# A change to a kernel

A Trainium2 kernel in raw Bass for eight cores. Each change is traced through the code before it is run; then its result is given, and at the end why.

## The inputs

From the reference program:

~~~python
D_MODEL = 1024
BATCH = 16
SEQ = 2048
DEPTH = 1
DEC_BATCH = 128
DEC_SEQ = 8
PAST_LEN = 16384
PAGE_SIZE = 128
N_HEADS = 8
QK_NOPE = 64
QK_ROPE = 32
QK_HEAD = QK_NOPE + QK_ROPE
V_HEAD = 64
Q_LORA = 384
KV_LORA = 256
ROPE_THETA = 10000.0
ATTN_SCALE = QK_HEAD ** -0.5
Q_BLOCK = 128
CONV_DIM = 512
CONV_WIDTH = 3
D_FF = int(math.ceil(8 * D_MODEL / 3 / 256)) * 256
ALPHA = (2.0 * DEPTH) ** 0.25
BETA = (8.0 * DEPTH) ** -0.25
LN_EPS = 1e-5
RMS_EPS = 1e-6
SPLITS = [Q_LORA, Q_LORA + KV_LORA, Q_LORA + KV_LORA + QK_ROPE, Q_LORA + KV_LORA + QK_ROPE + 3 * CONV_DIM]
N_IN = SPLITS[-1] + 2 * D_MODEL
def setup_inputs(seed: int = 0) -> dict:
    key = jax.random.key(seed)
    ks = jax.random.split(key, 32)
    n_pages = PAST_LEN // PAGE_SIZE
    n_pool = -(-5 * DEC_BATCH * n_pages // 4)
    L = DEPTH
    def nrm(k, shape, scale):
        return jax.random.normal(k, shape, jnp.float32) * scale
    page_table = jax.random.permutation(ks[5], n_pool)[:DEC_BATCH * n_pages].reshape(DEC_BATCH, n_pages).astype(jnp.int32)
    return {
        'x_prompt': nrm(ks[0], (BATCH, SEQ, D_MODEL), 1.0),
        'x_sample': nrm(ks[1], (DEC_BATCH, DEC_SEQ, D_MODEL), 1.0),
        'cache_kv_latent': nrm(ks[2], (L, n_pool, PAGE_SIZE, KV_LORA), 1.0),
        'cache_k_rope': nrm(ks[3], (L, n_pool, PAGE_SIZE, QK_ROPE), 1.0),
        'state_conv': nrm(ks[4], (L, DEC_BATCH, CONV_WIDTH - 1, CONV_DIM), 1.0),
        'page_table': page_table,
        'c_prompt': nrm(ks[6], (BATCH, D_MODEL), 1.0),
        'c_sample': nrm(ks[7], (DEC_BATCH, D_MODEL), 1.0),
        'w_ada': nrm(ks[8], (L, D_MODEL, 6 * D_MODEL), 0.5 * D_MODEL ** -0.5),
        'b_ada': nrm(ks[9], (L, 6 * D_MODEL), 0.01),
        'w_in': nrm(ks[10], (L, D_MODEL, N_IN), D_MODEL ** -0.5),
        'q_norm_g': 1.0 + nrm(ks[11], (L, Q_LORA), 0.01),
        'kv_norm_g': 1.0 + nrm(ks[12], (L, KV_LORA), 0.01),
        'w_uq': nrm(ks[13], (L, Q_LORA, N_HEADS * QK_HEAD), Q_LORA ** -0.5),
        'w_ukv': nrm(ks[14], (L, KV_LORA, N_HEADS, QK_NOPE + V_HEAD), KV_LORA ** -0.5),
        'w_oa': nrm(ks[15], (L, N_HEADS * V_HEAD, D_MODEL), BETA * (N_HEADS * V_HEAD) ** -0.5),
        'conv_w': nrm(ks[16], (L, CONV_WIDTH, CONV_DIM), CONV_WIDTH ** -0.5),
        'w_oc': nrm(ks[17], (L, CONV_DIM, D_MODEL), BETA * CONV_DIM ** -0.5),
        'w_o': nrm(ks[18], (L, D_MODEL, D_MODEL), BETA * D_MODEL ** -0.5),
        'ln1_g': 1.0 + nrm(ks[19], (L, D_MODEL), 0.01),
        'ln1_b': nrm(ks[20], (L, D_MODEL), 0.01),
        'w_ff1': nrm(ks[21], (L, D_MODEL, D_FF), D_MODEL ** -0.5),
        'w_ff3': nrm(ks[22], (L, D_MODEL, D_FF), D_MODEL ** -0.5),
        'w_ff2': nrm(ks[23], (L, D_FF, D_MODEL), BETA * D_FF ** -0.5),
        'ln2_g': 1.0 + nrm(ks[24], (L, D_MODEL), 0.01),
        'ln2_b': nrm(ks[25], (L, D_MODEL), 0.01),
    }
~~~

## The kernel

This version passes the check below. Parts that the changes do not touch are left out, as marked.

~~~python
import numpy as np
import ml_dtypes
from contextlib import ExitStack
import concourse.bass as bass
import concourse.mybir as mybir
from concourse.bass_utils import run_bass_kernel_spmd
F32 = mybir.dt.float32
BF16 = mybir.dt.bfloat16
I32 = mybir.dt.int32
AF = mybir.ActivationFunctionType
ALU = mybir.AluOpType
AX = mybir.AxisListType
D = 1024
NH = 8
# ... lines 15 to 19 left out
NIN = 4256
# ... lines 21 to 25 left out
PB, SB, T = 2, 16, 8
# ... lines 27 to 34 left out
NV = PB + SB
TS = 4
SW = 128 * TS
NFC = DFF // 128
NFG = NFC // 2
# ... lines 40 to 42 left out
NH2 = 3
NWR = 3
WNAMES = (("w_ada", D, 6 * D), ("w_in", D, NIN), ("w_uq", QL, NH * QKH), ("w_ukv", KVL, NH * 128), ("w_oa", NH * VH, D),
          ("w_oc", CD, D), ("w_o", D, D), ("w_ff1", D, DFF), ("w_ff3", D, DFF), ("w_ff2", DFF, D))
def build(SEQ, NPG, NPOOL):
    NST = SEQ // SW
    NS = PB * NST
# ... lines 50 to 65 left out
    wd = {n: din(n, [a, b]) for n, a, b in WNAMES}
    bada_d = din("b_ada", [1, 6 * D]); badaf_d = din("b_adaf", [128, 16])
# ... lines 68 to 77 left out
    cbT_d = dtmp("cbT_d", [NS + 1, 128, 4, SW], BF16)
    w13_d = dtmp("w13_d", [NFG, 128, 2, 8, 256], BF16); adap_d = dtmp("adap_d", [PB, 4 * D], F32); adas_d = dtmp("adas_d", [SB, T, 4 * D], F32)
    base = (nc.sbuf_base + 191) // 64 * 64
    mark = {"at": base}
    def sb(name, shape, dt=F32):
        off = mark["at"]
        n = 1
        for s in shape[1:]:
            n *= s
        mark["at"] = off + (n * (2 if dt == BF16 else 4) + 31) // 32 * 32
        assert mark["at"] <= nc.sbuf_usable_end, (name, mark["at"])
        return nc.alloc_sbuf_tensor_at("sb_" + name, list(shape), dt, offset=off)
    def sem(name):
        return es.enter_context(nc.semaphore(name))
# ... lines 92 to 127 left out
    w1_begin = mark["at"]
# ... lines 129 to 133 left out
    cb2 = sb("cb2", [128, 4, SW], BF16)
    assert mark["at"] <= w1_begin
    mark["at"] = c_end
    wada = sb("wada", [128, 8, 2 * D], BF16); cTf = sb("cTf", [128, 8, NV])
    assert mark["at"] <= c_end + NXB * TOK * LAT * 2 + 8192 + 1024 + 4096
    mark["at"] = w1_begin
    w_in1 = sb("w_in1", [128, 8, GATE0], BF16); w_uq = sb("w_uq", [128, 3, NH * QKH], BF16)
    hT = [sb(f"hT{i}", [128, 8, SW], BF16) for i in range(2)]; xr = [sb(f"xr{i}", [128, SW]) for i in range(NXR)]
    Z = sb("Z", [128, TS, CONV0])
    nb_begin = mark["at"]
    nb = sb("nb", [128, TS, KR0], BF16); nT = sb("nT", [128, 5, SW], BF16)
    krt = sb("krt", [128, TS, QKR]); krb = sb("krb", [128, TS, QKR], BF16)
    rt1 = [sb(f"rt1_{i}", [128, NH, QKR]) for i in range(2)]; rt2 = [sb(f"rt2_{i}", [128, NH, QKR]) for i in range(2)]
    qb = [sb(f"qb{i}", [128, NH, QKH], BF16) for i in range(2)]; qTp = sb("qTp", [QKH, NH, SW], BF16)
    ks_begin = mark["at"]
    Kst = sb("Kst", [QKN, NH, SW], BF16); krS = sb("krS", [QKR, 1, SW], BF16)
    vs_begin = mark["at"]
    Vst = sb("Vst", [128, NH, TS, VH + 1], BF16)
    u_begin = mark["at"]
    U = sb("U", [128, 4, 2 + SW])
    cg_begin = mark["at"]
    cg = [sb(f"cg{i}", [128, SW]) for i in range(2)]; cvt = [sb(f"cvt{i}", [128, SW]) for i in range(2)]; cbT = sb("cbT", [128, 4, SW], BF16)
    p_end = mark["at"]
    mark["at"] = vs_begin
    Us = sb("Us", [128, 4, SB, 2 + T])
    mark["at"] = nb_begin
    wukT = sb("wukT", [64, NH, KVL], BF16)
    mark["at"] = cg_begin
# ... lines 162 to 168 stand in the diff
    w_g = sb("w_g", [128, 8, 2 * D], BF16); w_oa = sb("w_oa", [128, 4, D], BF16); w_oc = sb("w_oc", [128, 4, D], BF16)
    tg_begin = mark["at"]
    TG = sb("TG", [128, 2, SW])
    mark["at"] = att_end
    wq = [sb(f"wq{i}", [128, 8, D], BF16) for i in range(2)]; badat = sb("badat", [NV, 4 * D])
    assert mark["at"] <= tg_begin
# ... lines 175 to 181 stand in the diff
    assert mark["at"] <= kv_begin - 1024
    mark["at"] = kv_begin
# ... lines 184 to 195 stand in the diff
    more_aT(att_end)
    mark["at"] = att_end
    w_f2 = sb("w_f2", [128, NFC, D], BF16); g2bc = sb("g2bc", [128, D])
    more_aT(nc.sbuf_usable_end)
    mark["at"] = b_begin
# ... lines 201 to 213 stand in the diff
    bank_out = [sem(f"bank_out{i}") for i in range(8)]
    ps_full = sem("ps_full")
    ring_at, small_at, small = [0], [0], [6, 7]
    n_full = [0]
# ... lines 218 to 229 left out
    def full(*k):
        return ps_full, filled_at[k]
    def freed(*k):
        return bank_out[bank_of[k]], freed_at[k]
    const_ld, c_ld, w1_ld, wada_ld, bada_ld = (sem(n) for n in ("const_ld", "c_ld", "w1_ld", "wada_ld", "bada_ld")); wq_ld = [sem("wq_ld0"), sem("wq_ld1")]
    ada_st = sem("ada_st"); c_silu = sem("c_silu"); adaf_rdy = sem("adaf_rdy")
    x_ld = [sem(f"x_ld{i}") for i in range(NXR)]
    hs_rdy, h_rdy, hT_st = sem("hs_rdy"), sem("h_rdy"), sem("hT_st")
    sq_rdy, sd_rdy, rinv_rdy, nb_rdy, ckv_rdy, lat_st = (sem(n) for n in ("sq_rdy", "sd_rdy", "rinv_rdy", "nb_rdy", "ckv_rdy", "lat_st"))
    krt_rdy, krb_rdy, kr_st = sem("krt_rdy"), sem("krb_rdy"), sem("kr_st")
    qnope_rdy, qr_rdy = sem("qnope_rdy"), sem("qr_rdy")
    cg_rdy, cb_st, cvo_st, us_ld, us_rdy, cvo_rdy = (sem(n) for n in ("cg_rdy", "cb_st", "cvo_st", "us_ld", "us_rdy", "cvo_rdy"))
    k_st, v_st, q_st, q_ld = sem("k_st"), sem("v_st"), sem("q_st"), [sem("q_ld0"), sem("q_ld1")]; k_ld = [sem(f"k_ld{i}") for i in range(NH)]; v_ld = [sem(f"v_ld{i}") for i in range(NH)]
    kv_ones, qrz_zero, qrz_act, qrz_dve, eps_rdy = sem("kv_ones"), sem("qrz_zero"), sem("qrz_act"), sem("qrz_dve"), sem("eps_rdy")
    nm_rdy, pv_done, o_rdy, oT_st = sem("nm_rdy"), sem("pv_done"), sem("o_rdy"), sem("oT_st")
# ... lines 245 to 251 stand in the diff
    g2_ld, ln2_ld, g1_ld = sem("g2_ld"), sem("ln2_ld"), sem("g1_ld")
    silu_rdy, mv2_rdy, lsd2_rdy, nmr2_rdy, xh2_rdy, y_rdy = (sem(n) for n in ("silu_rdy", "mv2_rdy", "lsd2_rdy", "nmr2_rdy", "xh2_rdy", "y_rdy"))
    y_st = [sem(f"y_st{i}") for i in range(NR)]; xr_ld = [sem(f"xr_ld{i}") for i in range(NR)]
    dve_step, act_step = sem("dve_step"), sem("act_step")
# ... lines 256 to 272 left out
    def chunks_of(si):
        return [(t, d) for t in range(TS) for d in range(si + 1)]
# ... lines 275 to 278 left out
    order = [b * NST + q for b in range(PB) for q in range(NST, 0, -1)]
    place = {p: i for i, p in enumerate(order)}
    heads = [(p, hh) for p in order for hh in range(NH)]
    blks = [(j, i) for j, (p, hh) in enumerate(heads) for i in range(len(blocks_of((p - 1) % NST)))]
    def last_block(j):
        return len(blocks_of((heads[j][0] - 1) % NST)) - 1
    blk_no = {ji: k for k, ji in enumerate(blks)}
    def pv_val(p, hh):
        j = place[p] * NH + hh
        return blk_no[j, last_block(j)] + 1
    def chunks_at(j, i):
        if j + 2 >= len(heads):
            return []
        cs, n = chunks_of((heads[j + 2][0] - 1) % NST), last_block(j) + 1
        return [(t, d) for c, (t, d) in enumerate(cs) if c * n // len(cs) == i]
# ... lines 294 to 297 left out
    def page_unit(i):
        return (i // (NU + 1)) * NU + i % (NU + 1) - 1
    def unit_of_page(n):
        return (n // NU) * (NU + 1) + n % NU + 1
# ... lines 302 to 308 stand in the diff
            y += 1
            while k < h0 + (h1 - h0) * y // n_yield:
                third(k)
                k += 1
        assert y == n_yield and k == h1, (y, n_yield)
    def group_a(a):
        return a // NST if a < NS else PB
    NROW = NS * TS + 1
    MERGES = [p - 1 for p in order] + [NS]
# ... lines 318 to 323 stand in the diff
        i = place[heads[blks[k][0]][0]]
        if i == 0:
            return []
        a, k0, k1 = MERGES[i - 1], step0[i] + (20 if i == 1 else 4), step0[i + 1]
# ... lines 328 to 332 left out
    def row_at(a, c):
        t = (c - 10) // 3
        return (a + 1) * TS + t if c >= 10 and c % 3 == 1 and t < TS and (a + 1) * TS + t < NROW else None
    def turned_after(a, t):
        return [n for n in ((a + 1) * TS + i for i in ((0, 1), (2,), (3,), ())[t]) if n < NROW]
    def w_use(a, g):
# ... lines 339 to 346 stand in the diff
    def pe_program(h):
        def open1(*k):
            if k[0] in SMALL:
                b = small[small_at[0] % len(small)]
# ... lines 351 to 375 left out
        def mm(o, lhs, rhs, KC):
            for kc in range(KC):
                m = h.matmul(o, lhs(kc), rhs(kc), start=kc == 0, stop=kc == KC - 1)
            return m
        def proj(p):
# ... lines 381 to 411 left out
            if p:
                yield
                h.wait_ge(*freed("nT", p, nt - 1))
# ... lines 415 to 434 left out
            else:
                h.wait_ge(*freed("nT", 0, 0))
# ... lines 437 to 457 left out
        def rowmax(j, t, d):
            p, hh = heads[j]
            if t == 0 and d == 0:
                if hh == 0:
                    h.wait_ge(q_ld[place[p] % 2], 16 * (place[p] // 2 + 1))
                if place[p] % NST == 0:
                    h.wait_ge(k_ld[hh], 16 * (place[p] // NST + 1))
# ... lines 465 to 472 left out
        def maxrow(j):
            h.wait_ge(nm_rdy, j + 1)
            open1("mr", j)
            o = bank_bf("mr", j)
            for t in range(TS):
                m = h.transpose(o[QKH:QKH + 2, t * 128:(t + 1) * 128], nm[j % 2][:, t, :], ident[:])
            filled(m)
        def scores(k):
# ... lines 481 to 485 left out
            if i == 0:
                h.wait_ge(*freed("mr", j))
# ... lines 488 to 494 left out
        def values(k):
            j, i = blks[k]
            p, hh = heads[j]
            k0 = 4 * ((p - 1) % NST)
            if i == 0:
                h.wait_ge(v_ld[hh], 16 * (place[p] // NST + 1))
                if j:
                    h.wait_ge(o_rdy, j)
            h.wait_ge(*freed("st", k))
            for kt, q0, off in blocks_of((p - 1) % NST)[i]:
# ... lines 505 to 507 left out
            m.then_inc(pv_done, 1)
        def out_transposes(p):
            h.wait_ge(o_rdy, (place[p] + 1) * NH)
            open2("oT", p)
            o = dbl_bf("oT", p)
# ... lines 513 to 516 left out
        def gate_rows(i):
            h.wait_ge(wq_ld[i % 2], 16 * 8 * (i // 2 + 1))
            o = open2("at", i)
            for c in range(2):
# ... lines 521 to 533 stand in the diff
                    j, i = blks[k]
                    scores(k)
                    for t, d in chunks_at(j, i):
                        rowmax(j + 2, t, d)
                    if i == maxrow_at(j) and j + 1 < len(heads):
                        maxrow(j + 1)
# ... lines 540 to 545 left out
                if k >= 3 and blks[k - 3] == ((j3 := blks[k - 3][0]), last_block(j3)) and heads[j3][1] == NH - 1:
                    out_transposes(heads[j3][0])
                if k < len(blks):
                    yield
            out_transposes(order[-1])
        def sample_queries():
            h.wait_ge(*freed("qb", 0, 0))
            h.wait_ge(*freed("wuk", 1))
            for kc in range(2):
                o = open2("qa", kc)
                for hh in range(NH):
# ... lines 557 to 580 left out
        def sample_scores(i):
            pr, k = unit(i)
            if k == 0:
                if i == 0:
                    h.wait_ge(*freed("qa", 1))
                    h.wait_ge(qrz_act, 2)
                    h.wait_ge(qrz_dve, 2)
                    h.wait_ge(*freed("krT", 0))
# ... lines 589 to 597 left out
            for a in range(2):
                for kc in range(2):
                    h.wait_ge(*freed("xt", i, a, kc))
            h.wait_ge(*freed("xr", i))
# ... lines 602 to 611 left out
        def sample_weights(i):
            pr, k = unit(i)
            h.wait_ge(*freed("s", i))
# ... lines 615 to 619 left out
        def sample_values(i):
            pr, k = unit(i)
            o = open1("pv", i)
            h.wait_ge(*freed("pt", i))
# ... lines 624 to 636 left out
        def sample_out():
            h.wait_ge(*freed("ol", NPAIR - 1))
            h.wait_ge(wk_ld, 16 * 2)
            o = open1("of")
            for hh in range(NH):
                for kc in range(2):
                    m = h.matmul(o[(hh % 2) * 64:(hh % 2) * 64 + 64, (hh // 2) * 128:(hh // 2) * 128 + 128], w_kv2[:, kc, hh * 128 + QKN:(hh + 1) * 128], OLT[:, kc, hh, :],
                                 start=kc == 0, stop=kc == 1, skip_group_check=True)
            filled(m)
        def merge(a, mc, part):
# ... lines 647 to 653 stand in the diff
                o = open1("g", a, mc, part)
# ... lines 655 to 660 stand in the diff
                    h.wait_ge(*freed("oT", a + 1))
            o = open2("yy", a, mc)
            mm(o[:, 0:n], lambda kc: w_oa[:, kc, cc], lambda kc: oT[:, kc, 0:n], 4)
            filled(mm(o[:, 512:512 + n], lambda kc: w_oc[:, kc, cc], lambda kc: cb2[:, kc, 0:n], 4))
        def h2_transposes(n):
            h.wait_ge(h2_rdy, n + 1)
            open1("h2T", n)
            o = bank_bf("h2T", n)
            for j in range(8):
                m = h.transpose(o[:, j * 128:(j + 1) * 128], h2[n % NH2][:, j * 128:(j + 1) * 128], ident[:])
            filled(m)
        def out_row(n):
            a, t = rows_of(n)
            if n == 0:
                h.wait_ge(wo_ld, 16 * 8)
            if t == 0:
# ... lines 677 to 683 stand in the diff
            for t in range(tiles_a(a)):
                h.wait_ge(*freed("h2T", a * TS + t))
            for c in range(NFC):
                i, v = w_use(a, c // 2)
                if c % 2 == 0:
                    h.wait_ge(fw_ld[i], 16 * v)
                o = open2("ff", a, c)
                for f in range(2):
                    m = mm(o[:, f * 512:f * 512 + n], lambda kc: w_slot[i][:, f, kc, (c % 2) * 128:(c % 2) * 128 + 128], lambda kc: h2Tb[:, kc, 0:n], 8)
# ... lines 693 to 695 left out
        def ffn_down(a):
            if a == 0:
                h.wait_ge(f2_ld, 16 * 11)
            for t in range(tiles_a(a)):
                o = open2("f2", a, t)
                for c in range(2):
                    for k in range(NFC):
                        if t == 0 and c == 0:
                            h.wait_ge(*freed("ff", a, k))
                        m = h.matmul(o[:, c * 512:(c + 1) * 512], aT[k][:, t * 128:(t + 1) * 128], w_f2[:, k, c * 512:(c + 1) * 512], start=k == 0, stop=k == NFC - 1)
# ... lines 706 to 716 left out
        for kc in range(2):
# ... lines 718 to 722 left out
        for _ in proj(0):
# ... lines 724 to 758 left out
    def act_program(h):
# ... lines 760 to 764 left out
        def out(ins, *k):
            ins.then_inc(freed(*k)[0], 1)
            past.append(freed(*k))
        def after(n=2):
            if len(past) >= n:
                h.wait_ge(*past[-n])
        def modulate(p, kc):
            b = (p - 1) // NST
            c = 8 * p + kc
            if kc == 0:
                if p > 1:
                    h.wait_ge(*full("b", p - 2, 3))
                    h.wait_ge(hT_st, 16 * (p - 1))
# ... lines 778 to 781 left out
        def proj(p):
# ... lines 783 to 803 left out
            def gate(j):
                h.wait_ge(*full("cv", p, j))
                if j >= 2:
                    h.wait_ge(*freed("cv", p, j - 2))
                elif p:
                    h.wait_ge(*freed("cv", p - 1, j + 2))
# ... lines 810 to 831 left out
            if p:
# ... lines 833 to 835 left out
                h.wait_ge(k_st, 16 * 9 * (p - 1))
# ... lines 837 to 842 left out
                h.wait_ge(v_st, 16 * (p - 1))
# ... lines 844 to 849 left out
                yield
            for i, (what, t) in enumerate(second_half(nt)):
                if i in yields_at(nt):
                    yield
                    ahead()
                if what == "uq":
                    if t >= 2:
                        h.wait_ge(*full("qb", p, t - 2))
                    elif p:
# ... lines 859 to 863 left out
                elif what == "cv":
# ... lines 865 to 867 left out
            yield
        def maxrow(j):
            p, hh = heads[j]
            h.wait_ge(*full("mr", j))
            if place[p] > 1 and hh == 0:
                h.wait_ge(pv_done, pv_val(order[place[p] - 2], NH - 1))
# ... lines 874 to 880 stand in the diff
                blk = blocks_of((heads[j][0] - 1) % NST)[i]
                w = 1024 if len(blk) > 1 else 256
                h.wait_ge(*full("st", k))
                if k >= 3:
                    h.wait_ge(pv_done, k - 2)
                after()
                src = dbl("st", k) if len(blk) > 1 else bank("st", k)
                out(h.activation(out=PTb[k % 3][:, 0:w], in_=src[:, 0:w], func=AF.Exp, scale=SCALE), "st", k)
                if i == maxrow_at(j) and j + 1 < len(heads):
                    maxrow(j + 1)
                for part in parts_at(k):
                    merge(*part)
                yield
# ... lines 894 to 927 left out
        for _ in proj(0):
            pass
        h.wait_ge(qrz_zero, 1)
        h.wait_ge(*freed("qb", 0, 0))
# ... lines 932 to 934 left out
        for kc in range(8):
# ... lines 936 to 956 left out
        def h2_out(n):
            t = n % TS
            h.wait_ge(*full("h2T", n))
# ... lines 960 to 980 left out
        for a in range(NS + 2):
            nt = tiles_a(a - 1) if a else 0
            for c in range(NFC):
# ... lines 984 to 987 left out
                if a <= NS:
                    n = 128 * tiles_a(a)
                    h.wait_ge(*full("ff", a, c))
                    if c >= 2:
                        h.wait_ge(*freed("ff", a, c - 2))
                    elif a:
                        h.wait_ge(*freed("ff", a - 1, NFC - 2 + c))
# ... lines 995 to 1006 left out
    def dve_program(h):
# ... lines 1008 to 1012 left out
        def out(ins, *k):
            ins.then_inc(freed(*k)[0], 1)
            past.append(freed(*k))
        def after(n=2):
# ... lines 1017 to 1026 left out
        def proj(p):
# ... lines 1028 to 1030 left out
            for t in range(nt):
                if p and t == 0:
                    h.wait_ge(nb_rdy, tile0(p))
                    h.wait_ge(lat_st, 16 * p)
# ... lines 1035 to 1045 left out
            if p:
                h.wait_ge(kr_st, 16 * p)
# ... lines 1048 to 1081 left out
            if p:
                yield
                h.wait_ge(k_st, 16 * 9 * (p - 1))
# ... lines 1085 to 1125 left out
            def conv_out(j):
                if p and j == 0:
                    h.wait_ge(cb_st, 16 * p)
# ... lines 1129 to 1131 left out
            for i, (what, t) in enumerate(second_half(nt)):
# ... lines 1133 to 1138 left out
                elif what == "qb":
                    h.wait_ge(*full("qb", p, t))
                    if p > 1 and t == 0:
                        h.wait_ge(q_st, 16 * (p - 1))
# ... lines 1143 to 1152 left out
                if what == "cv" and (p == 0 or (p - 1) % NST == NST - 1):
                    if p > NST:
                        h.wait_ge(cvo_st, 16 * ((p - 1) // NST + 1))
# ... lines 1156 to 1169 left out
        def maxrow(j):
            if j >= 2:
                h.wait_ge(*full("mr", j - 2))
            m, x, g = nmx[j % 2], mx[j % 2], nm[j % 2]
            si = (heads[j][0] - 1) % NST
            if si >= 1:
                after(1)
                up(h.tensor_reduce(out=m[:, :], in_=x[:, :, 0:si + 1], axis=AX.X, op=ALU.max, negate=True))
            after(1)
            up(copy(g[:, :, 0], m[:, :]))
            after(1)
            up(h.tensor_tensor(out=g[:, :, 1], in0=m[:, :], in1=g[:, :, 0], op=ALU.subtract), nm_rdy)
        def normalise_head(j):
            p, hh = heads[j]
            a = acc[:, 0:TS * 65].rearrange("p (t e) -> p t e", e=65)
            h.wait_ge(pv_done, pv_val(p, hh))
            after()
            up(h.reciprocal(out=rl[hh % 2][:], in_=a[:, :, 64:65]))
            if place[p] and hh == 0:
                h.wait_ge(*full("oT", order[place[p] - 1]))
            after(1)
            up(mul(O[:, :, hh * VH:(hh + 1) * VH], a[:, :, 0:VH], rl[hh % 2][:].to_broadcast([128, TS, VH])), o_rdy)
        def out_copy(p):
            h.wait_ge(*full("oT", p))
            if place[p]:
                h.wait_ge(*full("yy", order[place[p] - 1] - 1, 7))
# ... lines 1196 to 1208 stand in the diff
                    for t, d in chunks_at(j, i):
                        rowmax(j + 2, t, d)
                    if i == last_block(j) and j + 2 < len(heads):
                        maxrow(j + 2)
# ... lines 1213 to 1216 left out
                if k >= 3 and blks[k - 3] == ((j3 := blks[k - 3][0]), last_block(j3)) and heads[j3][1] == NH - 1:
                    out_copy(heads[j3][0])
                if k >= 2 and blks[k - 2] == ((j2 := blks[k - 2][0]), last_block(j2)):
                    normalise_head(j2)
                if k < len(blks):
                    yield
            out_copy(order[-1])
        def gate_rows(i):
            h.wait_ge(*full("at", i))
            if i == 0:
                h.wait_ge(bada_ld, 16)
# ... lines 1228 to 1230 left out
            src, b = dbl("at", i)[0:NV], badat[:, i * D:(i + 1) * D]
            if i == 2:
                out(h.scalar_tensor_tensor(out=adst[:], in0=src, scalar=1.0, in1=b, op0=ALU.add, op1=ALU.add), "at", i)
            else:
                out(add(adst[:], src, b), "at", i)
        def merge(a, mc, part):
# ... lines 1237 to 1240 left out
            h.wait_ge(*freed("g", a, mc, 0))
            h.wait_ge(*freed("g", a, mc, 1))
# ... lines 1243 to 1246 left out
            if c >= 2:
                h.wait_ge(mT_st[c % 2], 16 * (c // 2))
# ... lines 1249 to 1324 left out
        for kc in range(2):
# ... lines 1326 to 1329 left out
        for kc in range(8):
# ... lines 1331 to 1337 left out
        for _ in proj(0):
# ... lines 1339 to 1343 left out
        for kc in range(2):
# ... lines 1345 to 1386 left out
        def residual(n):
            r = R[n % NR]
            h.wait_ge(h2_rdy, n + 1)
# ... lines 1390 to 1408 left out
        for mc in range(8):
            for part in range(3):
                merge(LAST, mc, part)
            if mc == 0:
                h.wait_ge(*full("of"))
# ... lines 1414 to 1425 left out
        for i in range(2):
            h.wait_ge(mT_st[i], 16 * (m_no(NS, 7) // 2))
# ... lines 1428 to 1458 left out
    def pool_program(h):
# ... lines 1460 to 1464 left out
        for kc in range(8):
            h.dma_start(out=wada[:, kc, :], in_=wd["w_ada"][kc * 128:(kc + 1) * 128, 0:2 * D]).then_inc(wada_ld, 16)
        for kc in range(8):
            h.dma_start(out=w_in1[:, kc, :], in_=wd["w_in"][kc * 128:(kc + 1) * 128, 0:GATE0]).then_inc(w1_ld, 16)
        for kc in range(3):
            h.dma_start(out=w_uq[:, kc, :], in_=wd["w_uq"][kc * 128:(kc + 1) * 128, :]).then_inc(w1_ld, 16)
        for kc in range(2):
            h.dma_start(out=w_kv[:, kc, :], in_=wd["w_ukv"][kc * 128:(kc + 1) * 128, :]).then_inc(w1_ld, 16)
# ... lines 1473 to 1476 left out
        weights = [(w_g, kc, wd["w_in"][kc * 128:(kc + 1) * 128, GATE0:NIN]) for kc in range(8)]
        weights += [(w, kc, wd[n][kc * 128:(kc + 1) * 128, :]) for w, n in ((w_oa, "w_oa"), (w_oc, "w_oc")) for kc in range(4)]
        def weight_load():
            w, kc, src = weights.pop(0)
            h.dma_start(out=w[:, kc, :], in_=src).then_inc(wg_ld, 16)
        casts = [(g, i) for g in range(NFG) for i in range(2)]
        def cast():
            g, i = casts.pop(0)
            src = wd["w_ff3" if i else "w_ff1"]
            h.dma_start(out=w13_d[g, :, i], in_=src.rearrange("(k p) n -> p k n", p=128)[:, :, g * 256:(g + 1) * 256]).then_inc(w13_st, 16)
        n_first = page_unit(H_PROJ // 3) + 3
        for n in range(NPU):
            pr, g = n // NU, n % NU
            j = n - n_first
            if j == 0:
                h.wait_ge(*freed("qb", NS, TS - 1))
                h.wait_ge(*freed("b", NS, 3))
                h.wait_ge(cb_st, 16 * (NS + 1))
                h.wait_ge(k_st, 16 * 9 * NS)
# ... lines 1496 to 1514 stand in the diff
            for a in range(2):
                m = 2 * n + a
                if m >= NXB:
# ... lines 1518 to 1523 stand in the diff
            cast()
# ... lines 1525 to 1535 stand in the diff
            if s is pool_step:
                n_step[0] += 1
                h.wait_ge(pool_step, n_step[0])
        h.wait_ge(ln1_ld, 32)
        for n in range(NROW):
            a, t = rows_of(n)
            if t == 0 and (a == 0 or group_a(a) != group_a(a - 1)):
                h.wait_ge(ada_ld, 32 * (group_a(a) + 1))
                step(h.tensor_tensor(out=ptmp[:], in0=G2[:], in1=ln1[:, 1, :], op=ALU.mult))
                step(h.tensor_tensor(out=B2[:], in0=B2[:], in1=ptmp[:], op=ALU.add))
                step(h.tensor_tensor(out=G2[:], in0=G2[:], in1=ln1[:, 0, :], op=ALU.mult))
            h.wait_ge(xh_rdy, n + 1)
            if n:
                h.wait_ge(h2_rdy, n)
            step(h.tensor_tensor(out=ptmp[:], in0=R[n % NR][:], in1=G2[:], op=ALU.mult))
            if n >= NH2:
                h.wait_ge(*full("h2T", n - NH2))
            step(h.tensor_tensor(out=h2[n % NH2][:], in0=ptmp[:], in1=B2[:], op=ALU.add), h2_rdy)
# ... lines 1554 to 1559 stand in the diff
        for o, i in ((ident[:], ident_d), (maskc[:], maskc_d), (maskt[:], maskt_d), (mnew[:], mnew_d), (qgbc[:], qg_d.partition_broadcast(128)),
                     (gkbc[:, 0:KVL], kvg_d.partition_broadcast(128)), (convw[:], convw_d), (ropep[:], ropep_d), (ropes[:], ropes_d), (badaf[:], badaf_d), (ptT[0:NPG, :], pt_d)):
            h.dma_start(out=o, in_=i).then_inc(const_ld, 16)
        def x_load(p):
            for kc in range(8):
# ... lines 1565 to 1567 left out
                if p:
                    src = xpT[kc * 128:(kc + 1) * 128, (p - 1) * SW:p * SW]
# ... lines 1570 to 1574 left out
        for p in range(NS + 1):
            nt, n, b = tiles(p), 128 * tiles(p), (p - 1) // NST
            r0 = (p - 1) * SW
            h.wait_ge(*hs(p, 7))
            h.dma_start(out=hT_d[spill(p), :, :, 0:n], in_=hT[p % 2][:, :, 0:n]).then_inc(hT_st, 16)
# ... lines 1580 to 1582 left out
            h.dma_start(out=krp[r0:r0 + n, :].rearrange("(t q) l -> q t l", q=128) if p else krs.rearrange("(t q) l -> q t l", q=128), in_=krt[:, 0:nt, :]).then_inc(kr_st, 16)
            h.wait_ge(ckv_rdy, tile0(p) + nt)
            h.dma_start(out=latp[r0:r0 + n, :].rearrange("(t q) l -> q t l", q=128) if p else lats.rearrange("(t q) l -> q t l", q=128), in_=Z[:, 0:nt, QL:KR0]).then_inc(lat_st, 16)
            if p:
                pos = ((p - 1) % NST) * SW
                h.wait_ge(*freed("K", p, 0))
                h.wait_ge(*freed("K", p, 1))
                h.dma_start(out=K_d[b, 0:QKN, :, pos:pos + SW], in_=Kst[:]).then_inc(k_st, 16)
                h.wait_ge(*freed("V", p, TS - 1))
                h.dma_start(out=V_d[b, :, :, pos // 128 * 65:(pos // 128 + TS) * 65], in_=Vst[:].rearrange("p h t e -> p h (t e)")).then_inc(v_st, 16)
                h.wait_ge(*freed("krT", p))
                for hh in range(NH):
                    h.dma_start(out=K_d[b, QKN:QKH, hh, pos:pos + SW], in_=krS[:, 0, :]).then_inc(k_st, 16)
            if p == 0 or (p - 1) % NST == NST - 1:
                h.wait_ge(cvo_rdy, (p - 1) // NST + 2 if p else 1)
                h.dma_start(out=convp[b] if p else convs, in_=cpo[:] if p else cso[:]).then_inc(cvo_st, 16)
            h.wait_ge(*freed("b", p, 3))
            h.dma_start(out=cbT_d[spill(p), :, :, 0:n], in_=cbT[:, :, 0:n]).then_inc(cb_st, 16)
# ... lines 1601 to 1607 stand in the diff
                h.wait_ge(pv_done, pv_val(order[i - 2], NH - 1))
            h.dma_start(out=qT[i % 2][0:QKH], in_=qT_d[order[i] - 1]).then_inc(q_ld[i % 2], 16)
        def k_load(b, hh):
            h.dma_start(out=Kt[0:QKH, hh, :], in_=K_d[b, :, hh, :]).then_inc(k_ld[hh], 16)
        def v_load(b, hh):
            h.dma_start(out=V[:, hh].rearrange("p t e -> p (t e)"), in_=V_d[b, :, hh, :]).then_inc(v_ld[hh], 16)
        def merge_load(a):
            n = 128 * tiles_a(a)
            i = MERGES.index(a)
# ... lines 1617 to 1623 stand in the diff
        def merge_store(a, mc):
            n = 128 * tiles_a(a)
            c = m_no(a, mc) - 1
            h.wait_ge(m_rdy, c + 1)
            h.dma_start(out=mT_d[a, :, mc, 0:n], in_=mTc[c % 2][:, 0:n]).then_inc(mT_st[c % 2], 16)
        def merge_done(a, mc):
            merge_store(a, mc)
            if mc == 7 and a != NS:
                merge_load(MERGES[MERGES.index(a) + 1])
        def ada_rows(g, c):
            return adap_d[g:g + 1, c * D:(c + 1) * D].partition_broadcast(128) if g < PB else adas_d[:, :, c * D:(c + 1) * D].rearrange("s t d -> (s t) d")
        def ada_store(i):
            h.wait_ge(*freed("at", i))
            h.dma_start(out=adap_d[:, i * D:(i + 1) * D], in_=adst[0:PB, :]).then_inc(ada_st, 16)
            h.dma_start(out=adas_d[:, :, i * D:(i + 1) * D], in_=adst[PB:NV, :].unsqueeze(1).to_broadcast([SB, T, D])).then_inc(ada_st, 16)
        h.dma_start(out=Kt[QKH:QKH + 2].rearrange("p h k -> p (h k)"), in_=ones_d).then_inc(kv_ones, 16)
        q_load(0)
        h.dma_start(out=badat[:], in_=bada_d[:, 2 * D:6 * D].partition_broadcast(NV)).then_inc(bada_ld, 16)
        k_load(0, 0)
        for hh in range(NH):
            if hh + 1 < NH:
# ... lines 1645 to 1650 stand in the diff
                ada_store(ADA_AT[k - 2])
            if k:
                for a, mc, part in parts_at(k - 1):
                    if part == 2:
                        merge_done(a, mc)
            if k >= 3 and blks[k - 3] == ((j := blks[k - 3][0]), last_block(j)):
                p, hh = heads[j]
                if place[p] % NST == NST - 1 and p != order[-1]:
                    h.wait_ge(pv_done, pv_val(p, hh))
                    k_load(place[p] // NST + 1, hh)
                    v_load(place[p] // NST + 1, hh)
                if hh == NH - 1 and place[p] + 2 < NS:
                    q_load(place[p] + 2)
        for a, mc, part in parts_at(len(blks) - 1):
            if part == 2:
                merge_done(a, mc)
        def x_rows(t_, a, t):
            return t_[a * SW + t * 128:a * SW + (t + 1) * 128, :]
        def gate_row_load(g):
            h.dma_start(out=g1bc[:], in_=ada_rows(g, 0)).then_inc(g1_ld, 16)
        def rows_load(g):
            for o, c in ((B2, 1), (G2, 2)):
                h.dma_start(out=o[:], in_=ada_rows(g, c)).then_inc(ada_ld, 16)
        def out_load(a):
            n = 128 * tiles_a(a)
            for c in range(m_no(a, 6) - 1, m_no(a, 7)):
                h.wait_ge(mT_st[c % 2], 16 * (c // 2 + 1))
            if a:
                h.wait_ge(*full("wo", a * TS - 1))
            h.dma_start(out=mT[:, :, 0:n], in_=mT_d[a, :, :, 0:n]).then_inc(mT_ld, 16)
# ... lines 1681 to 1686 left out
            h.dma_start(out=x_rows(yp, a, t) if a < NS else ys, in_=R[n % NR][:]).then_inc(y_st[n % NR], 16)
        def w_load(a, g):
            i, v = w_use(a, g)
            h.dma_start(out=w_slot[i][:], in_=w13_d[g]).then_inc(fw_ld[i], 16)
# ... lines 1691 to 1701 stand in the diff
            row_load(n)
# ... lines 1703 to 1711 stand in the diff
            row_load(n)
        out_load(1)
        h.dma_start(out=g2bc[:], in_=ada_rows(0, 3)).then_inc(g2_ld, 16)
        for i in range(2):
            h.dma_start(out=ln2[i][:], in_=lnd[2 + i].partition_broadcast(128)).then_inc(ln2_ld, 16)
        for a in range(NS + 2):
            nprev = tiles_a(a - 1) if a else 0
            new = 0 < a <= NS and group_a(a) != group_a(a - 1)
            for c in range(NFC):
# ... lines 1721 to 1723 left out
                g = c // 2 + NWR
                if c % 2 and a < NS:
                    h.wait_ge(*full("ff", a, c))
                    w_load(a + g // NFG, g % NFG)
# ... lines 1728 to 1733 stand in the diff
                if c % 2 == 0 and 4 <= c < 4 + 2 * nprev:
                    n = (a - 1) * TS + (c - 4) // 2
                    if n + NR < NROW:
                        h.wait_ge(y_st[n % NR], 16 * (n // NR + 1))
                        row_load(n + NR)
            if a + 2 <= NS:
                out_load(a + 2)
                if group_a(a + 2) != group_a(a + 1):
                    h.wait_ge(mv_rdy, (a + 2) * TS)
                    gate_row_load(group_a(a + 2))
                    h.wait_ge(h2_rdy, (a + 2) * TS)
# ... lines 1745 to 1757 stand in the diff
        @block.tensor
        def _(h):
            pe_program(h)
        @block.scalar
        def _(h):
            act_program(h)
        @block.vector
        def _(h):
            dve_program(h)
        @block.gpsimd
        def _(h):
            pool_program(h)
        @block.sync
        def _(h):
# ... lines 1772 to 1780 left out
def run(inputs, SEQ, NPG, NPOOL, PAST):
# ... lines 1782 to 1831 left out
def kernel(**inputs):
    SEQ = inputs["x_prompt"].shape[1]
# ... lines 1834 to 1836 left out
~~~

## The check

Each version is built for the chip and then run in the instruction-level simulator with its race detector on. The run must end, and the outputs must be finite and agree with the reference within bounds. A version can fail by a data race, a semaphore race, a deadlock, NaN or inf, wrong values, a read of memory that it has not written, or a refusal by the build. The simulator fills memory that was never written with NaN and refuses most reads of bytes that still belong to an earlier tile. The race detector takes semaphore waits and drains, with what follows from them, as order. Queue order serves between TensorE's matmuls and transposes, except in the row-tile case below; on another engine it does not order a compute instruction's write after an earlier compute instruction's read, whatever the distance. It also counts as data races, when nothing orders them, two engines on one PSUM bank and 32-partition quadrant, reads included; two matmuls from different row tiles of one tiling mode into one bank and quadrant; and two Pool instructions in which different Q7 cores both read or both write the same 16 partitions, the cores being counted from each operand's start partition. A wait on an engine's compute instruction covers its earlier compute instructions. Most reads of SBUF or PSUM bytes last written under another tensor's name are refused, padding included.

## Change 1, to the kernel above

~~~diff
--- before.py
+++ after.py
@@ -162,7 +162,12 @@
     junk = [sb(f"junk{i}", [128, SW], BF16) for i in range(2)]
     mark["at"] = w1_begin
     Kt = sb("Kt", [QKH + 2, NH, SEQ], BF16); V = sb("V", [128, NH, NTS, VH + 1], BF16)
-    mark["at"] = max(mark["at"], w1_begin + 49408)
+    k_end = mark["at"]
+    w_o = []
+    for kc in range(8):
+        mark["at"] = w1_begin + kc * SEQ * 2 + SEQ
+        w_o.append(sb(f"w_o{kc}", [128, D], BF16))
+    mark["at"] = max(k_end, w1_begin + 49408)
     qT = [sb(f"qT{i}", [QKH + 2, NH, SW], BF16) for i in range(2)]
     PTb = [sb(f"PTb{i}", [128, 2 * SW], BF16) for i in range(3)]; O = sb("O", [128, TS, NH * VH], BF16); oT = sb("oT", [128, 4, SW], BF16)
     att_end = mark["at"]
@@ -175,7 +180,8 @@
     mark["at"] = tg_begin
     adst = sb("adst", [NV, D])
     mark["at"] = c_end
-    w_o = sb("w_o", [128, 8, D], BF16)
+    g1bc = sb("g1bc", [128, D]); g_begin = mark["at"]; G2 = sb("G2", [128, D]); B2 = sb("B2", [128, D]); tmp = sb("tmp", [128, D])
+    m_at = mark["at"]
     mT = sb("mT", [128, 8, SW], BF16)
     r_begin = mark["at"]
     R = [sb(f"R{i}", [128, D]) for i in range(NR)]; ptmp = sb("ptmp", [128, D])
@@ -184,12 +190,24 @@
     ln2 = [sb("ln2g", [128, D])]
     assert mark["at"] <= w1_begin
     mark["at"] = w1_begin
-    tmp = sb("tmp", [128, D]); h2 = [sb(f"h2_{i}", [128, D], BF16) for i in range(NH2)]
-    g1bc = sb("g1bc", [128, D]); g_begin = mark["at"]; G2 = sb("G2", [128, D]); B2 = sb("B2", [128, D]); ln1 = sb("ln1", [128, 2, D])
-    h2Tb = sb("h2Tb", [128, 8, SW], BF16); w_fs = [sb(f"w_fs{i}", [128, 2, 8, 256], BF16) for i in range(NWR)]; SIL = [sb(f"SIL{i}", [128, SW]) for i in range(2)]
-    assert mark["at"] <= att_end - 8192
+    holes = [w1_begin + kc * SEQ * 2 for kc in range(8)]
+    def hole(i, name, dt):
+        mark["at"] = holes[i]
+        t = sb(name, [128, D] if dt == BF16 else [128, SW], dt)
+        assert mark["at"] <= holes[i] + SEQ
+        return t
+    h2 = [hole(i, f"h2_{i}", BF16) for i in range(NH2)]
+    SIL = [hole(NH2 + i, f"SIL{i}", F32) for i in range(2)]
+    aT = [None] * 6
+    for i in range(3):
+        mark["at"] = holes[NH2 + 2 + i]
+        aT[2 * i], aT[2 * i + 1] = sb(f"aT{2 * i}", [128, SW], BF16), sb(f"aT{2 * i + 1}", [128, SW], BF16)
+        assert mark["at"] <= holes[NH2 + 2 + i] + SEQ
+    mark["at"] = w1_begin + NH * SEQ * 2
+    ln1 = sb("ln1", [128, 2, D])
+    h2Tb = sb("h2Tb", [128, 8, SW], BF16); w_fs = [sb(f"w_fs{i}", [128, 2, 8, 256], BF16) for i in range(NWR)]
+    assert mark["at"] <= att_end - 4096
     ln2 += [sb("ln2b", [128, D])]
-    aT = []
     def more_aT(end):
         while len(aT) < NFC and mark["at"] + 2 * SW <= end:
             aT.append(sb(f"aT{len(aT)}", [128, SW], BF16))
@@ -201,13 +219,15 @@
     more_aT(c_end)
     assert len(aT) == NFC
     mark["at"] = c_end
-    w_fo = [sb(f"w_fo{i}", [128, 2, 8, 256], BF16) for i in range(2)]
-    w_fm = sb("w_fm", [128, 2, 8, 256], BF16)
+    mark["at"] = g_begin
+    w_fo = [sb("w_fg", [128, 2, 8, 256], BF16)]
+    mark["at"] = m_at
+    w_fo.append(sb("w_fm", [128, 2, 8, 256], BF16))
     mark["at"] = r_begin + 4 * D
-    w_fr = sb("w_fr", [128, 2, 8, 256], BF16)
-    mark["at"] = g_begin
-    w_fg = sb("w_fg", [128, 2, 8, 256], BF16)
-    w_slot = w_fs + w_fo + [w_fm, w_fr, w_fg]
+    w_fo.append(sb("w_fr", [128, 2, 8, 256], BF16))
+    mark["at"] = w1_begin
+    w_fo.append(sb("w_fk", [128, 2, 8, 256], BF16))
+    w_slot = w_fs + w_fo
     pair = [es.enter_context(nc.psum_tensor(f"ps_pair{i}", [128, 1024], F32)) for i in range(3)]
     one = [es.enter_context(nc.psum_tensor(f"ps_one{i}", [128, 512], F32)) for i in range(2)]
     acc = one[1]
@@ -245,7 +265,7 @@
     xb_ld = [sem(f"xb_ld{i}") for i in range(NXB)]
     s_negm, s_corr, s_ol = sem("s_negm"), sem("s_corr"), sem("s_ol")
     wg_ld, wk_ld, v_ones, wo_ld, ln1_ld, ada_ld = (sem(n) for n in ("wg_ld", "wk_ld", "v_ones", "wo_ld", "ln1_ld", "ada_ld"))
-    hc_ld, oT_ld, mT_st, mT_ld = sem("hc_ld"), sem("oT_ld"), [sem("mT_st0"), sem("mT_st1")], sem("mT_ld")
+    hc_ld, cc_ld, oT_ld, mT_st, mT_ld = sem("hc_ld"), sem("cc_ld"), sem("oT_ld"), [sem("mT_st0"), sem("mT_st1")], sem("mT_ld")
     m_rdy, mv_rdy, lsd_rdy, nmr_rdy, xh_rdy = (sem(n) for n in ("m_rdy", "mv_rdy", "lsd_rdy", "nmr_rdy", "xh_rdy"))
     h2_rdy, pool_step, gb_rdy = sem("h2_rdy"), sem("pool_step"), sem("gb_rdy")
     w13_st = sem("w13_st"); fw_ld = [sem(f"fw_ld{i}") for i in range(len(w_slot))]; f2_ld = sem("f2_ld")
@@ -302,7 +322,8 @@
     N_THIRD = 3 * NUNIT
     H_PROJ = 3 * (NUNIT * 60 // 136)
     Y_PROJ = 19 * NS
-    Y_ATT = 6 + len(blks)
+    Y_PRE = 16
+    Y_ATT = Y_PRE + len(blks)
     def weave(steps, third, h0, h1, n_yield):
         y, k = 0, h0
         for _ in steps:
@@ -318,6 +339,7 @@
     LAST = MERGES[NS - 1]
     step0 = [blk_no[i * NH, 0] for i in range(NS)] + [len(blks)]
     ADA_AT = {20: 0, 28: 1, 44: 2, 52: 3}
+    QUARTER_AT = (0, 1, 2, 3, 6, 7, 8, 9)
     def m_no(a, mc):
         return 8 * MERGES.index(a) + mc + 1
     def parts_at(k):
@@ -339,8 +361,8 @@
         if a < NS or g < 3:
             k = NFG * a + g
             return k % NWR, k // NWR + 1
-        if g < 7 or g == NFG - 1:
-            return NWR + min(g - 3, 4), 1
+        if g < 7:
+            return NWR + g - 3, 1
         k = NFG * a + g - 4
         return k % NWR, k // NWR + 1
     SMALL = ("krT", "qb", "mr", "xr", "pt", "pv", "ol", "h2T")
@@ -521,13 +543,14 @@
                 m = mm(o[0:NV, c * 512:(c + 1) * 512], lambda kc: cTs[:, kc, :], lambda kc: wq[i % 2][:, kc, c * 512:(c + 1) * 512], 8)
             filled(m)
         def attention():
-            for _ in range(4):
+            for _ in range(8):
                 yield
             h.wait_ge(kv_ones, 16)
             for j in range(2):
-                for t, d in chunks_of((order[0] - 1) % NST):
+                for i, (t, d) in enumerate(chunks_of((order[0] - 1) % NST)):
                     rowmax(j, t, d)
-                yield
+                    if i % 4 == 3:
+                        yield
             maxrow(0)
             for k in range(len(blks) + 2):
                 if k < len(blks):
@@ -647,7 +670,7 @@
             n = 128 * tiles_a(a)
             cc = slice(mc * 128, (mc + 1) * 128)
             if mc == 0 and part == 0:
-                h.wait_ge(hc_ld, 32 * (MERGES.index(a) + 1))
+                h.wait_ge(hc_ld, 16 * (MERGES.index(a) + 1))
                 if a == MERGES[0]:
                     h.wait_ge(wg_ld, 16 * 16)
             if part < 2:
@@ -655,6 +678,7 @@
                 filled(mm(o[:, 0:n], lambda kc: w_g[:, kc, part * D + mc * 128:part * D + (mc + 1) * 128], lambda kc: hT2[:, kc, 0:n], 8))
                 return
             if mc == 0:
+                h.wait_ge(cc_ld, 16 * (MERGES.index(a) + 1))
                 if a == NS:
                     h.wait_ge(oT_ld, 16)
                 else:
@@ -677,7 +701,7 @@
                 h.wait_ge(mT_ld, 16 * (a + 1))
             o = open2("wo", n)
             for c in range(2):
-                m = mm(o[:, c * 512:(c + 1) * 512], lambda kc: mT[:, kc, t * 128:(t + 1) * 128], lambda kc: w_o[:, kc, c * 512:(c + 1) * 512], 8)
+                m = mm(o[:, c * 512:(c + 1) * 512], lambda kc: mT[:, kc, t * 128:(t + 1) * 128], lambda kc: w_o[kc][:, c * 512:(c + 1) * 512], 8)
             filled(m)
         def ffn_up(a):
             n = 128 * tiles_a(a)
@@ -874,7 +898,7 @@
             after()
             out(h.copy(out=qT[place[p] % 2][QKH:QKH + 2, hh, :], in_=bank_bf("mr", j)[QKH:QKH + 2, 0:SW]), "mr", j)
         def attention():
-            for _ in range(6):
+            for _ in range(Y_PRE):
                 yield
             maxrow(0)
             for k, (j, i) in enumerate(blks):
@@ -1196,13 +1220,15 @@
             after()
             out(copy(oT[:].rearrange("p c (t q) -> p t c q", q=128), dbl_bf("oT", p).rearrange("p (t c q) -> p t c q", c=4, q=128)), "oT", p)
         def attention():
-            for _ in range(4):
+            for _ in range(8):
                 yield
             for j in range(2):
-                for t, d in chunks_of((order[0] - 1) % NST):
+                for i, (t, d) in enumerate(chunks_of((order[0] - 1) % NST)):
                     rowmax(j, t, d)
-                maxrow(j)
-                yield
+                    if i == 15:
+                        maxrow(j)
+                    if i % 4 == 3:
+                        yield
             for k in range(len(blks) + 2):
                 if k < len(blks):
                     j, i = blks[k]
@@ -1496,19 +1522,6 @@
                 h.wait_ge(v_st, 16 * NS)
                 h.wait_ge(q_st, 16 * NS)
                 h.wait_ge(cvo_st, 16 * (PB + 1))
-            if j in (0, 1, 5, 7):
-                i = (0, 1, 5, 7).index(j)
-                if i >= 2:
-                    h.wait_ge(*full("at", i - 2))
-                for kc in range(8):
-                    h.dma_start(out=wq[i % 2][:, kc, :], in_=wd["w_ada"][kc * 128:(kc + 1) * 128, (2 + i) * D:(3 + i) * D]).then_inc(wq_ld[i % 2], 16)
-            elif j >= 12 and weights:
-                if j == 12:
-                    h.wait_ge(*freed("at", 3))
-                for _ in range(4):
-                    weight_load()
-            elif j >= 12 and casts:
-                cast()
             if 2 * n == NXB:
                 h.wait_ge(cvo_st, 16)
                 h.memset(Vst[:, :, :, VH:VH + 1], 1.0).then_inc(v_ones, 1)
@@ -1518,6 +1531,19 @@
                     h.wait_ge(*full("pv", unit_of_page((m - NXB) // 2)))
                 h.indirect_dma_start(out=Xb[m % NXB][:, :], out_offset=None, in_=pool_d[g][:, :],
                                      in_offset=bass.IndirectOffsetOnAxis(ap=ptT[0:NPG, 2 * pr + a:2 * pr + a + 1], axis=0)).then_inc(xb_ld[m % NXB], 16)
+            if j in QUARTER_AT:
+                i, half = QUARTER_AT.index(j) // 2, QUARTER_AT.index(j) % 2
+                if i >= 2 and half == 0:
+                    h.wait_ge(*full("at", i - 2))
+                for kc in range(4 * half, 4 * half + 4):
+                    h.dma_start(out=wq[i % 2][:, kc, :], in_=wd["w_ada"][kc * 128:(kc + 1) * 128, (2 + i) * D:(3 + i) * D]).then_inc(wq_ld[i % 2], 16)
+            elif j >= 12 and weights:
+                if j == 12:
+                    h.wait_ge(*freed("at", 3))
+                for _ in range(min(3, len(weights))):
+                    weight_load()
+            elif j >= 12 and casts:
+                cast()
         while weights:
             weight_load()
         while casts:
@@ -1525,11 +1551,9 @@
         h.wait_ge(*full("pv", unit_of_page(NPU - 3)))
         for kc in range(2):
             h.dma_start(out=w_kv2[:, kc, :], in_=wd["w_ukv"][kc * 128:(kc + 1) * 128, :]).then_inc(wk_ld, 16)
-        h.wait_ge(o_rdy, NS * NH)
-        h.wait_ge(*full("oT", order[-1]))
-        h.wait_ge(*freed("of"))
+        h.wait_ge(pv_done, pv_val(order[NS - 3], NH - 1))
         for kc in range(8):
-            h.dma_start(out=w_o[:, kc, :], in_=wd["w_o"][kc * 128:(kc + 1) * 128, :]).then_inc(wo_ld, 16)
+            h.dma_start(out=w_o[kc][:], in_=wd["w_o"][kc * 128:(kc + 1) * 128, :]).then_inc(wo_ld, 16)
         n_step = [0]
         def step(ins, s=pool_step):
             ins.then_inc(s, 1)
@@ -1554,6 +1578,7 @@
             if n == TS - 1:
                 h.wait_ge(*full("yy", NS, 7))
                 for k in range(11):
+                    h.wait_ge(*full("ff", 0, k))
                     h.dma_start(out=w_f2[:, 2 * k:2 * k + 2, :], in_=wd["w_ff2"].rearrange("(k p) n -> p k n", p=128)[:, 2 * k:2 * k + 2, :]).then_inc(f2_ld, 16)
     def sp_program(h):
         h.dma_start(out=cTf[:], in_=cT_d).then_inc(c_ld, 16)
@@ -1601,7 +1626,7 @@
             if p:
                 h.wait_ge(*freed("qb", p, TS - 1))
                 h.dma_start(out=qT_d[p - 1], in_=qTp[:]).then_inc(q_st, 16)
-        for st, v in ((hT_st, NS + 1), (lat_st, NS + 1), (kr_st, NS + 1), (cb_st, NS + 1), (cvo_st, PB + 1), (q_st, NS), (k_st, 9 * NS), (v_st, NS)):
+        for st, v in ((hT_st, NS + 1), (lat_st, NS + 1), (kr_st, NS + 1), (q_st, NS - 1), (k_st, 9 * (NS - 1)), (v_st, NS - 1)):
             h.wait_ge(st, 16 * v)
         def q_load(i):
             if i > 1:
@@ -1617,7 +1642,7 @@
             if i:
                 h.wait_ge(*full("yy", MERGES[i - 1], 7))
             h.dma_start(out=hT2[:, :, 0:n], in_=hT_d[a, :, :, 0:n]).then_inc(hc_ld, 16)
-            h.dma_start(out=cb2[:, :, 0:n], in_=cbT_d[a, :, :, 0:n]).then_inc(hc_ld, 16)
+            h.dma_start(out=cb2[:, :, 0:n], in_=cbT_d[a, :, :, 0:n]).then_inc(cc_ld, 16)
             if a == NS:
                 h.wait_ge(oT_st, 16)
                 h.dma_start(out=oT[:, :, 0:n], in_=oT_d).then_inc(oT_ld, 16)
@@ -1645,6 +1670,8 @@
                 k_load(0, hh + 1)
             v_load(0, hh)
         q_load(1)
+        for st, v in ((cb_st, NS + 1), (cvo_st, PB + 1), (q_st, NS), (k_st, 9 * NS), (v_st, NS)):
+            h.wait_ge(st, 16 * v)
         merge_load(MERGES[0])
         for k in range(len(blks)):
             if k - 2 in ADA_AT:
@@ -1691,11 +1718,14 @@
         h.wait_ge(o_rdy, NS * NH)
         for i in range(2):
             h.dma_start(out=ln1[:, i, :], in_=lnd[i].partition_broadcast(128)).then_inc(ln1_ld, 16)
-        gate_row_load(0)
-        rows_load(0)
+        h.wait_ge(w13_st, 16 * 2 * NFG)
+        for g in range(NWR):
+            w_load(0, g)
         merge_store(LAST, 0)
         h.wait_ge(*freed("of"))
         h.dma_start(out=oT_d, in_=oTs[:]).then_inc(oT_st, 16)
+        gate_row_load(0)
+        rows_load(0)
         out_load(0)
         h.wait_ge(oT_st, 16)
         for n in range(TS):
@@ -1703,9 +1733,6 @@
         for mc in range(1, 8):
             merge_store(LAST, mc)
         merge_load(NS)
-        h.wait_ge(w13_st, 16 * 2 * NFG)
-        for g in range(NWR):
-            w_load(0, g)
         for mc in range(8):
             merge_store(NS, mc)
         for n in range(TS, NR):
@@ -1728,6 +1755,9 @@
                 if c % 2 and a == NS and g + 4 < NFG - 1:
                     h.wait_ge(*full("ff", a, c))
                     w_load(a, g + 4)
+                if c == 15 and a == NS:
+                    h.wait_ge(*full("ff", a, c))
+                    w_load(a, NFG - 1)
                 if c % 2 == 1 and 3 <= c < 3 + 2 * nprev:
                     n = (a - 1) * TS + (c - 3) // 2
                     y_store(n)
@@ -1745,13 +1775,14 @@
                     rows_load(group_a(a + 2))
             if a == NS - 1:
                 h.wait_ge(*full("wo", NROW - 1))
-                for g in (3, 4, 5):
-                    w_load(NS, g)
+                h.wait_ge(h2_rdy, NROW)
+                w_load(NS, 3)
+                w_load(NS, 4)
                 for n in ((NS - 2) * TS + 1, (NS - 2) * TS + 2):
                     h.wait_ge(y_st[n % NR], 16 * (n // NR + 1))
+                w_load(NS, 5)
+                h.wait_ge(*full("h2T", NROW - 1))
                 w_load(NS, 6)
-                h.wait_ge(h2_rdy, NROW)
-                w_load(NS, NFG - 1)
         for i in range(NR):
             h.wait_ge(y_st[i], 16 * ((NROW - i + NR - 1) // NR))
     with nc.Block() as block:
~~~

### Trace

1. The diff, hunk by hunk.
 - Layout A: `w_o` becomes eight tensors in the upper halves of the `Kt` heads.
 - Layout B: `g1bc`, `G2`, `B2`, `tmp` go to `c_end`, followed by `mT`, `R`.
 - Layout C: `h2`, `SIL`, `aT0..5` go to the lower halves of the `Kt` heads. `ln1`, `h2Tb`, `w_fs` start at `w1_begin + NH*SEQ*2`. The assert is relaxed to `att_end - 4096`.
 - Layout D: the `w_fo` slots become w_fg, w_fm, w_fr, w_fk.
 - Semaphores and counts: `cc_ld` is new, `Y_PRE` is 16, `QUARTER_AT` is new, `w_use` changes.
 - PE, ACT, DVE: attention prologue yields, the merge waits, `w_o[kc]`.
 - Pool: `wq` and weight loads follow the gathers; `w_o` waits on `pv_done`; `w_f2` waits on `ff`.
 - SP: phase-end waits are split; `cc_ld`; `w_load(0, g)` and the gate rows move; the last-group loads change.

2. Sizes, with offsets from `w1_begin`. `Kt` is 8·2048·2 = 32768 bytes. `V` is 8·16·65·2 = 16640 and ends at 49408. `qT` 2·8192 ends at 65792. `PTb` 3·2048 ends at 71936. `O` 4096 ends at 76032. `oT` 4096 ends at 80128, which is `att_end`.

3. Does `w_o` overwrite live keys? `w_o[kc]` covers keys 1024..2047 of head kc. `order` is 4,3,2,1,8,7,6,5, so `order[NS - 3]` is 7, with si = 2. The remaining programs 6 and 5 have si 1 and 0 and reach key 1023 at most. `h.wait_ge(pv_done, pv_val(order[NS - 3], NH - 1))` follows every read of the upper halves and the second batch's K loads. This closes.

4. Prologue yields. Chunks for si = 3 number 16, so each of two heads yields 4 times, after 8 plain yields: 8 + 8 = 16 = `Y_PRE`. ACT yields 16. DVE calls `maxrow(j)` at i == 15, before its last yield of the head. The counts agree with `assert y == n_yield`.

5. Slots of the last group, with NFG 11 and NWR 3. For a = 8, g = 0,1,2 give k = 88,89,90, slots 1,2,0. g = 3..6 use slots 3..6. g = 7 gives k = 91, slot 1, v 31; g = 10 gives k = 94, slot 1, v 32. Its load waits `full("ff", a, 15)`, the last read of g = 7. This closes. The w_fk load waits `full("h2T", NROW - 1)` and `full("wo", NROW - 1)`, which end the reads of h2_0, h2_1, w_o0 and w_o1.

6. `QUARTER_AT` gives 4 loads per half, 8 per quarter, which matches `16 * 8 * (i // 2 + 1)`. `cc_ld` is raised once per merge load and waited at 16·(index + 1). Both close.

7. The split SP waits. Before `q_load(0)` the new line lowers three of its counts, to `(q_st, NS - 1), (k_st, 9 * (NS - 1)), (v_st, NS - 1)`, and drops `cb_st` and `cvo_st`. The full counts are waited only after `q_load(1)`. What is loaded in between? `ones_d` into `Kt[QKH:QKH + 2]`, `q_load(0)`, `badat`, K and V of batch 0, `q_load(1)`. The DRAM reads are of batch 0, and qT_d[3] and qT_d[2]; the program-8 stores touch batch 1 and qT_d[7]. DVE waits q_st 16·(p-1) before writing `qTp`, so seven stores have really landed. The DRAM side closes.

8. Is the SBUF side clear? `h.dma_start(out=badat[:], ...)` writes `badat`, which starts at att_end + 2·16384 = 112896 and runs 16384 bytes to 129280, on partitions 0..17. The projection buffers, from the same base:
 - `w_in1` 8·2208·2 = 35328; `w_uq` 4608, to 39936; `hT` 16384, to 56320; `xr` NXR·2048.
 - `Z` 10752, `nb` 5120, `nT` 5120, `krt` 512, `krb` 256, `rt1`/`rt2` 4096, `qb` 3072, `qTp` 8192, `Kst` 8192, `krS` 1024. These add up to 46336.
 - `Vst` therefore starts at 102656 + NXR·2048 and is 4160 bytes. `U` 8224, `cg` and `cvt` 8192, and `cbT` 4096 follow.

 NXR is in a left-out line. With NXR = 4, `Vst` is 110848..115008 and meets `badat` at 112896. With 3, it is 108800..112960 and meets it by 64 bytes. With 2, `cbT` is 127328..131424 and meets it. With 8, `Vst` is 119040..123200, inside it.

9. Who still reads those bytes? SP issues `h.dma_start(out=V_d[b, ...], in_=Vst[:]...).then_inc(v_st, 16)` for p = 8, then the `cbT_d` store with `cb_st`. The eighth `v_st` increment is not required by 16·(NS - 1), and `cb_st` is not waited at all before `badat`. The `freed("V", p, TS - 1)` wait orders the writer of `Vst` but not the DMA's read of it. Same-queue issue gives no such order: the Trainium skill's DMA page says completion is not FIFO per issuing engine and that the completion semaphore is the ordering an author has. For each NXR tried, a store source is overwritten by an unordered DMA. The old line waited all of them in full.

10. The moved `w_load(0, g)`. New offsets: `ln1` 32768..40960, `h2Tb` to 49152, `w_fs0` to 57344, `w_fs1` to 65536, `w_fs2` 65536..73728. The assert accepts 73728 against 76032. `O` is 71936..76032, so `w_fs2` covers its first 1792 bytes: all of tile t = 0 and 768 bytes of t = 1.

11. Is PE finished with `O` when `w_fs2` is loaded? SP now runs `h.wait_ge(o_rdy, NS * NH)`, the `ln1` loads, `h.wait_ge(w13_st, 16 * 2 * NFG)`, then `w_load(0, 2)`. PE runs `out_transposes(order[-1])`, whose first line is `h.wait_ge(o_rdy, (place[p] + 1) * NH)`, the same value 64, and which then transposes `O`. Both engines are released by the same increment.

12. Could another wait order them? `w13_st` counts Pool's casts, issued in the page loop or in `while casts`, before Pool's later waits. The gather waits there concern earlier pages' `pv`. The weave ends its thirds by attention's last yield, and PE makes its final transposes after it. SP's last `merge_done` concerns merges in `parts_at`, up to k = len(blks) - 1, and `merge_load(LAST)` waits `yy` of the merge before. `merge_store(LAST, 0)`, whose `m_rdy` would cover the transposes, now comes after the loads. No printed wait orders the DMA write behind the PE read. This is a second unordered pair, free of any hidden constant.

13. Remaining places. `ln2b` (73728..77824) and aT6, aT7 lie on `O` and `oT`; the `ln2` load follows the `merge_store(NS, mc)` waits, which cover PE's reads of `oT`. `G2` and `B2` at `c_end` are loaded after `freed("of")`. `w_f2` now waits `full("ff", 0, k)` up to k = 10 in Pool's row 3, after h2 row 3 is made. Whether PE, ACT or DVE needs h2 row 4 before ff 10 is in left-out lines; nothing printed shows a cycle.

14. Weighing. The `badat` load against the program-8 store sources is met first, and the `w_fs2` load against the reads of `O` follows near the end of attention. Both are SBUF accesses that no semaphore orders, on every schedule. The forecast is a data race reported by the detector.

Verdict before the run: it fails with a data race (chance of passing: 4 in 100).

### Result

The version failed with a data race.

~~~text
RaceCondition: Single-core race (core 0)
WRITE(sb_badat_174) without proper synchronization with prior op READ(sb_Vst_140) that updates v_st to 128, but this WRITE only waited on v_st >= 112. Both are SDMA packets (numbered per (queue, engine) ring, over the whole run, in the order their producers registered them): prior is packets on HWDGE queue of SP (qSPDynamicHW) engines 0,1,2,3,4,5,6,7,8,9,10,11,12,13,14,15 (#200 on engine 0); current is packets on HWDGE queue of SP (qSPDynamicHW) engines 0,1,2,3,4,5,6,7,8 (#214 on engine 0): the two DMAs spray these bytes over their engines differently (or the simulator does not know which engi [cut]
Prior Instruction I-48849 :  SP DMACopy out=[dt.bfloat16@V_d_set+1065740:[[1040, 1024], [1, 1], [1, 260]]] in=[dt.bfloat16@sb_Vst_140_set:[[2080, 128], [260, 8], [1, 260]]] queue=qSPDynamicHW mode=Copy oob_is_err=True cce_op=AluOpType.bypass single_packet=False ant_dge_precooked=False  update:S[v_st]+=16
Current Instruction I-48873 :  SP DMACopy out=[dt.float32@sb_badat_174_set:[[4096, 18], [1, 4096]]] in=[dt.float32@b_ada_set+2048:[[0, 18], [1, 4096]]] queue=qSPDynamicHW mode=Copy oob_is_err=True cce_op=AluOpType.bypass single_packet=False ant_dge_precooked=True  update:S[bada_ld]+=16
~~~

## Trying a fix

Steps 8 and 9 found this fault: program 8's Vst store raises v_st to 128, while the badat write has only v_st >= 112 behind it. The badat load must follow the full waits, cb_st included. Step 11's slip is mended too: w_fs2 needs the last oT transposes behind it.

~~~diff
--- before.py
+++ after.py
@@ -1664,5 +1664,4 @@
         h.dma_start(out=Kt[QKH:QKH + 2].rearrange("p h k -> p (h k)"), in_=ones_d).then_inc(kv_ones, 16)
         q_load(0)
-        h.dma_start(out=badat[:], in_=bada_d[:, 2 * D:6 * D].partition_broadcast(NV)).then_inc(bada_ld, 16)
         k_load(0, 0)
         for hh in range(NH):
@@ -1673,4 +1672,5 @@
         for st, v in ((cb_st, NS + 1), (cvo_st, PB + 1), (q_st, NS), (k_st, 9 * NS), (v_st, NS)):
             h.wait_ge(st, 16 * v)
+        h.dma_start(out=badat[:], in_=bada_d[:, 2 * D:6 * D].partition_broadcast(NV)).then_inc(bada_ld, 16)
         merge_load(MERGES[0])
         for k in range(len(blks)):
@@ -1719,4 +1719,5 @@
         for i in range(2):
             h.dma_start(out=ln1[:, i, :], in_=lnd[i].partition_broadcast(128)).then_inc(ln1_ld, 16)
+        h.wait_ge(*full("oT", order[-1]))
         h.wait_ge(w13_st, 16 * 2 * NFG)
         for g in range(NWR):
~~~

The badat load now stands behind v_st 128 and the full cb_st, k_st and q_st counts, and DVE still gets its one bada_ld increment. The early q, K and V loads keep their place and end below Vst. The oT wait puts PE's reads of O before w_fs2; PE reaches it without the later SP work, so no cycle is seen. Left-out lines and the moved Pool loads may still hide a fault, which keeps the odds moderate. Chance of passing: 70 in 100.

The patched version passed the check.

The run confirms the order of the `badat` load in the simulator; the patched version was not run on a chip. The patch cures the fault and keeps the split, giving up `badat`'s overlap with the last stores. "cb_st included" is not required for `badat`: `Vst` meets it only with NXR at least 3, so `cbT` starts at 129376 or later, past 129280. The `oT` wait was not tested alone.

## Why change 1 failed

The deciding rule is in the Trainium skill's DMA page: nothing orders DMAs across the 16 engines, and only the full semaphore count shows that a DMA has finished. Within one ring, that is one queue of one engine, a later write does come after an earlier read, but the message puts the `Vst` store on engines 0 to 15 and the `badat` load on engines 0 to 8, with the shared bytes spread differently. Before the change, the full phase-end waits stood ahead of every load that SP issues for the attention phase. On a chip `badat` could overwrite `Vst` rows not yet stored, corrupting batch 1's values, so the hazard is not the checker's alone.

The trace in hindsight. The forecast of a data race was right, and step 9 decided it: "The eighth `v_st` increment is not required by 16·(NS - 1)". Its "Same-queue issue gives no such order" is too broad: it holds across rings, not for a later write after an earlier read in one ring. Step 8 rested on the left-out NXR and tried 2, 3, 4 and 8. The reported overlap needs 102656 + NXR·2048 + 4160 to exceed 112896, so NXR is at least 3 and the case of 2 falls away.

The second pair, `w_fs2` over the first 1792 bytes of `O` in steps 10 to 12, is likely real. The patched version orders it with `full("oT", order[-1])`, though no message reported it. Step 13's open doubt about the `w_f2` waits is settled for the simulator: those waits stay and the patched version ends.

To carry over. When a phase-end wait on store semaphores is lowered or moved later, list every DMA and engine write that can now run before the full count and compare its SBUF bytes with the sources of the last stores, not just the DRAM rows that a load reads. When loads move ahead of waits they used to follow, find what else those waits ordered.
